# A change to a kernel

A Trainium2 kernel in Tile for eight cores. Each change is traced through the code before it is run; then its result is given, and at the end why.

## The inputs

From the reference program:

~~~python
D_MODEL = 1024
BATCH = 1
SEQ = 256
DEPTH = 2
HEAD_DIM = 64
ROPE_THETA = 10000.0
Q_BLOCK = 128
NORM_EPS = 1e-6
NEG_INF = -1e30
NSA_HEADS = 8
NSA_GROUPS = 2
NSA_HPG = NSA_HEADS // NSA_GROUPS
CMP_LEN = 32
CMP_STRIDE = 16
CMP_HIDDEN = 256
SEL_LEN = 64
SEL_TOPN = 16
WINDOW = 512
FORCE_SCORE = 1e4
RET_HEADS = 4
RET_QK_DIM = 64
RET_V_DIM = 128
RET_CHUNK = 128
FOX_HEADS = 8
D_FF = 2816
N_EXPERTS = 8
TOP_K = 2
D_FF_EXPERT = 3584
N_DENSE = (DEPTH + 1) // 2
N_MOE = DEPTH // 2
NSA_Q = NSA_HEADS * HEAD_DIM
NSA_KV = NSA_GROUPS * HEAD_DIM
RET_QK = RET_HEADS * RET_QK_DIM
RET_V = RET_HEADS * RET_V_DIM
FOX_W = FOX_HEADS * HEAD_DIM
IN_SPLITS = (NSA_Q, NSA_KV, NSA_KV, NSA_KV, NSA_KV, NSA_KV, NSA_KV, 3 * NSA_HEADS,
             RET_QK, RET_QK, RET_V, RET_V,
             FOX_W, FOX_W, FOX_W, FOX_HEADS,
             3 * D_MODEL)
D_IN = sum(IN_SPLITS)
kernel_name = 'hybrid_nsa_retention_fox_moe_block'
_drawn_inputs = setup_float32
def setup_float32(seed: int = 0) -> dict:
    key = jax.random.key(0)
    keys = iter(jax.random.split(key, 32))
    def nrm(shape, scale):
        return jax.random.normal(next(keys), shape, jnp.float32) * scale
    D = D_MODEL
    L_dh = CMP_LEN * HEAD_DIM
    return {
        'x': nrm((BATCH, SEQ, D), 1.0),
        'c': nrm((BATCH, D), 1.0),
        'ada_w': nrm((DEPTH, D, 6 * D), 0.5 * D ** -0.5),
        'ada_b': nrm((DEPTH, 6 * D), 0.02),
        'norm_mix': 1.0 + nrm((DEPTH, D), 0.02),
        'norm_ffn': 1.0 + nrm((DEPTH, D), 0.02),
        'w_in': nrm((DEPTH, D, D_IN), D ** -0.5),
        'cmp_k_pe': nrm((DEPTH, CMP_LEN, HEAD_DIM), 0.1),
        'cmp_k_w1': nrm((DEPTH, L_dh, CMP_HIDDEN), L_dh ** -0.5),
        'cmp_k_w2': nrm((DEPTH, CMP_HIDDEN, HEAD_DIM), CMP_HIDDEN ** -0.5),
        'cmp_v_pe': nrm((DEPTH, CMP_LEN, HEAD_DIM), 0.1),
        'cmp_v_w1': nrm((DEPTH, L_dh, CMP_HIDDEN), L_dh ** -0.5),
        'cmp_v_w2': nrm((DEPTH, CMP_HIDDEN, HEAD_DIM), CMP_HIDDEN ** -0.5),
        'fox_f_bias': 3.0 + nrm((DEPTH, FOX_HEADS), 0.5),
        'w_read_nsa': nrm((DEPTH, NSA_Q, D), NSA_Q ** -0.5),
        'w_read_ret': nrm((DEPTH, RET_V, D), RET_V ** -0.5),
        'w_read_fox': nrm((DEPTH, FOX_W, D), FOX_W ** -0.5),
        'w_out': nrm((DEPTH, D, D), D ** -0.5),
        'ffn_w1': nrm((N_DENSE, D, D_FF), D ** -0.5),
        'ffn_w3': nrm((N_DENSE, D, D_FF), D ** -0.5),
        'ffn_w2': nrm((N_DENSE, D_FF, D), D_FF ** -0.5),
        'router_w': nrm((N_MOE, D, N_EXPERTS), D ** -0.5),
        'moe_w1': nrm((N_MOE, N_EXPERTS, D, D_FF_EXPERT), D ** -0.5),
        'moe_w3': nrm((N_MOE, N_EXPERTS, D, D_FF_EXPERT), D ** -0.5),
        'moe_w2': nrm((N_MOE, N_EXPERTS, D_FF_EXPERT, D), D_FF_EXPERT ** -0.5),
        'final_norm': 1.0 + nrm((D,), 0.02),
    }
def setup_float32(seed=0):
    import zlib
    import numpy as np
    out = dict(_drawn_inputs(seed))
    spreads = {}
    factors = {'norm_mix': 4.91,
     'norm_ffn': 3.58,
     'cmp_k_pe': 8.0,
     'cmp_k_w2': 2.843,
     'cmp_v_pe': 6.912,
     'final_norm': 2.804}
    for name, (base, spread) in spreads.items():
        noise = np.random.default_rng([zlib.crc32(name.encode()), seed]).standard_normal(out[name].shape)
        drawn = base * np.exp(spread * noise) if base else spread * noise
        out[name] = __import__('jax').numpy.asarray(drawn.astype(out[name].dtype))
    for name, factor in factors.items():
        out[name] = (out[name] * factor).astype(out[name].dtype)
    return out
def setup_inputs():
    return {k: jnp.asarray(v).astype(jnp.bfloat16) for k, v in setup_float32(0).items()}
~~~

## The kernel

This version passes the check below. Parts that the changes do not touch are left out, as marked.

~~~python
import math
import numpy as np
import ml_dtypes
import concourse.bass as bass
from concourse import mybir
BF = mybir.dt.bfloat16
F32 = mybir.dt.float32
H = mybir.dt.float16
U16 = mybir.dt.uint16
ALU = mybir.AluOpType
ACTF = mybir.ActivationFunctionType
AX = mybir.AxisListType
# ... lines 13 to 40 left out
def _tables():
# ... lines 42 to 63 left out
    cs = np.zeros((128, 4, 256), np.float32)
    for q in range(2):
        cs[:, 2 * q] = np.cos(ang)
        cs[:, 2 * q + 1] = np.sin(ang)
    cs[64:, 2], cs[64:, 3] = 1.0, 0.0
    t["cs"] = cs
# ... lines 70 to 75 left out
    dec = np.zeros((4, 2, 128, 2, 128), np.float32)
    for h in range(4):
        lg = math.log(1.0 - 2.0 ** (-5.0 - h))
        for qh in range(2):
            for kh in range(2):
                d0 = (qh * 128 + i[None, :]) - (kh * 128 + i[:, None])
                dec[h, qh, :, kh] = np.where(d0 >= 0, np.exp(np.maximum(d0, 0) * lg), 0.0) * 0.125
    t["dec"] = dec.reshape(1024, 256)
    return t
def kernel(tc, ins, outs):
# ... lines 86 to 88 left out
    pid = nc.partition_id()
    ORDERED = {pe.engine, dve.engine, act.engine}
    SYNC = mybir.DependencyInfo(mybir.DependencyClass.Sync, mybir.DependencyReason.DATA)
    with (
        tc.sbuf_pool(name="cst", bufs=1) as cp,
# ... lines 94 to 97 left out
    ):
# ... lines 99 to 101 left out
        def load(out, in_, split=1):
            n = out.shape[1]
            for q in range(split):
                z = slice(q * n // split, (q + 1) * n // split)
                i = sp.dma_start(out=out if split == 1 else out[:, z], in_=in_ if split == 1 else in_[:, z])
# ... lines 107 to 112 left out
        for nm, n in (("TM", TMW), ("KV", 128), ("A", 128), ("B", 128), ("C", 128), ("E", 64)):
            OFF[nm], o_ = o_, o_ + 16 * n
        for nm, n in (("k1", 8192), ("v1", 8192), ("k2", 256), ("v2", 256), ("RG", 2048), ("MG", 6144), ("rd", 2048), ("rr", 1024), ("wo", 2048)):
# ... lines 116 to 118 left out
        def wt(nm, shape, l):
            return rp.tile(shape, BF, name=f"{nm}_{l}", offset=OFF[nm])
        def PS(dt=F32):
            _cnt[0] += 1
            w = 512 if dt == F32 else 1024
            return pp.tile([128, w], dt, name=f"ps{_cnt[0]}", tag="ps")
        def mm(out, lhsT, rhs, start, stop):
            return pe.matmul(out, lhsT=lhsT, rhs=rhs, start=start, stop=stop)
        def warm(n):
            p = PS()
            for _ in range(n):
                mm(p[:, 0:256], identb, identb_t[:, 2:4, :], True, True)
# ... lines 131 to 134 left out
        rows = cp.tile([128, 128], BF, name="rows")
# ... lines 136 to 147 left out
        identb_t = cp.tile([128, 4, 128], BF, name="cbt")
# ... lines 149 to 155 left out
        act.dma_start(out=rows[24:25, :], in_=ins["final_norm"][:].unsqueeze(0))
        for l in range(2):
            for q, nm in enumerate(("cmp_k_pe", "cmp_v_pe")):
                b = 32 + l * 32 + q * 16
                act.dma_start(out=rows[b : b + 16, :], in_=ins[nm][l].rearrange("(j h) d -> j (h d)", h=2))
        xs = cp.tile([128, 2, 128], BF, name="xs")
        act.dma_start(out=xs[:], in_=ins["x"][0].rearrange("(j p) d -> p j d", p=128))
        identf = cp.tile([128, 128], F32, name="identf")
        act.dma_start(out=identf[:], in_=T["identf"][:, :])
        identh_t = cp.tile([128, 128], H, name="identh")
        act.dma_start(out=identh_t[:], in_=T["ch"][:, :])
        identh = identh_t[:]
        Rmf = cp.tile([128, 128], F32, name="Rmf")
        cs = cp.tile([128, 4, 256], F32, name="cs")
        U = cp.tile([128, 256], H, name="U")
        iota1 = cp.tile([128, 256], H, name="iota1")
        cmt = cp.tile([128, 2, 16], F32, name="cm")
        dec = cp.tile([128, 256], F32, name="dec")
        fb = cp.tile([128, 2], BF, name="fb")
        rw = cp.tile([128, 8, 8], BF, name="rw")
        def load_tables():
            load(cs[:], T["cs"][:, :, :])
            load(Rmf[:], T["Rm"][:, :])
            load(U[:], T["U"][:, :])
            load(fb[:], ins["fox_f_bias"][:, :].rearrange("l o -> o l").to_broadcast([128, 2]))
        def load_tables2():
            load(cmt[:], T["cm"][:, :, :])
            load(dec[:], T["dec"][bass.ds(pid * 128, 128), :])
        nhalf = cp.tile([128, 2], F32, name="nhalf")
        pool.memset(nhalf[:], -0.5)
        rt = PS(BF)
# ... lines 187 to 198 stand in the diff
        xT = ap.tile([128, 256], F32, name="xT", tag="xT", bufs=2)
        dve.tensor_copy(xT[:], xp[:, 0:256])
        th = tp.tile([128, 8], F32, name="thc")
        act.activation(th[:], cols[:, 0:8], ACTF.Tanh, scale=0.5)
        sc2 = tp.tile([128, 8], F32, name="sc2")
        dve.scalar_tensor_tensor(sc2[:], in0=th[:], scalar=1.0, in1=cols[:, 0:8], op0=ALU.add, op1=ALU.mult)
        scb = cp.tile([128, 8], H, name="scb")
        dve.tensor_scalar(scb[:], in0=sc2[:], scalar1=0.5, scalar2=None, op0=ALU.mult)
        _ag = [0]
        def allgather(mine, w, pool_=None, tag=None, bufs=1):
            _ag[0] += 1
            ev = (pool_ or ap).tile([128, 8, w], H, name=f"ev{_ag[0]}", tag=tag or f"ev{_ag[0]}", bufs=bufs)
# ... lines 211 to 218 left out
        def mod_mm(l, mine):
            w = ada[l]
            p = PS()
# ... lines 222 to 224 left out
            dve.tensor_tensor(mine.bitcast(F32), in0=p[:, 0:6], in1=cols[:, 8 + 6 * l : 14 + 6 * l], op=ALU.add)
        def mod_fin(l, ev):
            g = cp.tile([128, 48], F32, name="modg")
            dve.tensor_copy(g[:].rearrange("p (r c) -> p r c", c=6), ev.bitcast(F32))
            m = cp.tile([128, 8], F32, name=f"mod{l}")
            dve.tensor_copy(m[:, 0:6], g[:].rearrange("p (j s) -> p j s", s=8)[:, :, bass.ds(pid, 1)].rearrange("p j o -> p (j o)"))
            for q, (c, nrm) in enumerate(((1, 20 + l), (4, 22 + l))):
                dve.scalar_tensor_tensor(
                    m[:, 6 + q : 7 + q], in0=m[:, c : c + 1], scalar=1.0, in1=cols[:, nrm : nrm + 1], op0=ALU.add, op1=ALU.mult
                )
            sh = cp.tile([128, 2, 8], H, name=f"sh{l}")
            dve.tensor_copy(sh[:, 0, :], g[:, 0:8])
            dve.tensor_tensor(sh[:, 1, :], in0=g[:, 0:8], in1=sh[:, 0, :], op=ALU.subtract)
            sh2 = cp.tile([128, 8], F32, name=f"shf{l}")
            dve.tensor_copy(sh2[:], g[:, 24:32])
            mods[l], shs[l] = m, (sh, sh2)
        modp = cp.tile([128, 12], H, name="modp")
        mod_mm(0, modp[:])
        mod_fin(0, allgather(modp[:], 12, cp)[:])
        def send_x(x, gsc, sh, low=False):
            w = PW + 258 if low else PW
            pay = ap.tile([128, w], H, name=f"pay{_ag[0]}", tag="pay")
            sq = tp.tile([128, 256], BF, name="sq")
            act.activation(sq[:], x[:], ACTF.Square)
            dve.tensor_scalar(pay[:, 0:256], in0=x[:], scalar1=gsc, scalar2=None, op0=ALU.mult)
            if low:
                dve.scalar_tensor_tensor(pay[:, PW : PW + 256], in0=x[:], scalar=gsc, in1=pay[:, 0:256], op0=ALU.mult, op1=ALU.subtract)
            if sh is not None:
                pool.tensor_copy(pay[:, 256:257], sh)
                if low:
                    pool.tensor_tensor(pay[:, PW + 256 : PW + 257], in0=sh, in1=pay[:, 256:257], op=ALU.subtract)
# ... lines 256 to 259 left out
            p = PS()
# ... lines 261 to 264 left out
        def get_rstd(ev):
            ss = tp.tile([128, 2], F32, name="ss")
            dve.tensor_reduce(
                ss[:], in_=ev[:, :, 258:262].bitcast(F32).rearrange("p r j -> p j r"), axis=AX.X, op=ALU.add
            )
            v = tp.tile([128, 2], F32, name="var")
            dve.tensor_scalar(v[:], in0=ss[:], scalar1=1.0 / 1024, scalar2=EPS, op0=ALU.mult, op1=ALU.add)
# ... lines 272 to 274 left out
        def rstd_row(r):
            p = PS()
            for j in range(2):
                mm(p[:, j * 128 : (j + 1) * 128], r[:, j : j + 1].to_broadcast([128, 128]), identf[:], True, True)
            rx = tp.tile([128, 257], F32, name="rx")
            pool.memset(rx[:, 256:257], 1.0)
            act.copy(rx[:, 0:256], p[:, 0:256])
            return rx
        W = {}
        def load_in(l):
            src = ins["w_in"]
            g64 = (pid // 4) * 64
            hr = pid // 2
            def new(nm, n):
                W[nm] = wt(nm, [128, 8, n], l)
                return W[nm]
            def ld(w, c, s, n):
                load(w[:, :, c : c + n], src[l, :, s].rearrange("(k p) f -> p k f", p=128), 1 if n < 128 else 2)
            w = new("TM", TMW)
            ld(w, 320, slice(1280, 1304), 24)
            ld(w, 344, slice(4376, 4384), 8)
            ld(w, 0, bass.ds(896 + g64, 64), 64)
# ... lines 297 to 311 stand in the diff
            w = new("E", 64)
            ld(w, 0, bass.ds(1304 + hr * 64, 64), 64)
        def load_cmp(l):
            for q, nm in enumerate("kv"):
                w1 = wt(nm + "1", [128, 16, 256], l)
                v = ins[f"cmp_{nm}_w1"][l].rearrange("(j p) h -> p j h", p=128)
# ... lines 318 to 321 left out
        def load_read(l):
            hr = pid // 2
            w = wt("RG", [128, 8, 128], l)
            load(w[:], ins["w_in"][l, :, bass.ds(2328 + hr * 128, 128)].rearrange("(k p) f -> p k f", p=128), 2)
            W["RG"] = w
            w = wt("MG", [128, 8, 384], l)
            for j in range(3):
                load(
                    w[:, :, j * 128 : (j + 1) * 128],
                    ins["w_in"][l, :, bass.ds(4384 + j * 1024 + pid * 128, 128)].rearrange("(k p) f -> p k f", p=128),
# ... lines 332 to 342 left out
        def mixing(l, ev, x, m):
# ... lines 344 to 346 left out
            def wcol(nm, c=0):
                return lambda k: w[nm][:, k, c : c + 128]
            def proj(lhs, low=False, lo=0):
                p = PS()
                for k in range(8):
                    mm(p[lo:128, 0:257], lhs(k), ev[:, k, 0:257], k == 0, k == 7 and not low)
                if low:
                    for k in range(8):
                        mm(p[lo:128, 0:257], lhs(k), ev[:, k, PW : PW + 257], False, k == 7)
                return p
            def evac(p, rx, lo=0):
                t = tt_()
                dve.tensor_tensor(t[lo:128], in0=p[lo:128, 0:257], in1=rx[lo:128], op=ALU.mult)
                return t
            half = bass.ds((pid % 2) * 128, 128)
            bp = PS()
            for k in range(8):
                mm(bp[:, 0:TMW], sh[:, 0, k : k + 1].to_broadcast([128, 128]), TM[:, k, :], k == 0, False)
                mm(bp[:, 320:TMW], sh[:, 1, k : k + 1].to_broadcast([128, 128]), TM[:, k, 320:TMW], False, k == 7)
            bias_tm = tp.tile([128, TMW], F32, name="btm")
            act.copy(bias_tm[:], bp[:, 0:TMW])
            r = get_rstd(ev)
            vt = ap.tile([128, 2, 320], H, name=f"vt{l}", tag="vt")
            zg = tp.tile([128, 2, 32], F32, name="zg")
            def tmproj(j):
                p = PS()
                for k in range(8):
                    mm(p[:, 0:TMW], ev[:, k, j * 128 : (j + 1) * 128], TM[:, k, :], k == 0, False)
                    mm(p[:, 320:TMW], ev[:, k, PW + j * 128 : PW + (j + 1) * 128], TM[:, k, 320:TMW], False, k == 7)
                return p
            def zgate(j, p):
                dve.scalar_tensor_tensor(
                    zg[:, j, :], in0=p[:, 320:352], scalar=r[:, j : j + 1], in1=bias_tm[:, 320:352], op0=ALU.mult, op1=ALU.add
                )
            def vtok(j, p):
                dve.scalar_tensor_tensor(
                    vt[:, j, :], in0=p[:, 0:320], scalar=r[:, j : j + 1], in1=bias_tm[:, 0:320], op0=ALU.mult, op1=ALU.add
                )
            def rot(t, z):
# ... lines 386 to 394 stand in the diff
                act.copy(rbs[z], p[z, 256:257])
                return rbs
            def rope_b(p, rbs, c, z):
                b = rab("rb")
                dve.scalar_tensor_tensor(b[z], in0=p[z, 0:256], scalar=rbs[z], in1=cs[z, c + 1, :], op0=ALU.add, op1=ALU.mult)
                return b
            def rope_o(a, b, nm, eng, z):
                o = tp.tile([128, 256], F32, name="q" + nm)
                eng.tensor_tensor(o[z], in0=a[z], in1=b[z], op=ALU.add)
                return o
            al, hi_ = slice(0, 128), slice(64, 128)
# ... lines 406 to 442 stand in the diff
            def hid_b(hvt, nm):
                hv, t = hvt
                u = tp.tile([128, 2, 15], F32, name="cu" + nm)
                dve.scalar_tensor_tensor(u[:], in0=t[:], scalar=1.0, in1=hv[:], op0=ALU.add, op1=ALU.mult)
                f = tp.tile([128, 2, 15], F32, name="cf" + nm)
                dve.tensor_scalar(f[:], in0=u[:], scalar1=0.5, scalar2=None, op0=ALU.mult)
                s = tp.tile([128, 2, 30], H, name="cs" + nm)
                split(s, f[:], 15)
                return s
            def scores(q, k, fox=False):
                S = PS()
                mm(S[:, 0:128], q[:, 0:128], k[:, 0:128], True, False)
                mm(S[:, 128:384], q[:, 128:256], k[:, 0:256], False, False)
                if fox:
                    for h in range(2):
                        mm(S[:, 0:128], lneg[:, h, 0:1].to_broadcast([128, 128]), U[:, 0:128], False, False)
                        mm(S[:, 128:384], lneg[:, h, 0:1].to_broadcast([128, 128]), U[:, 0:256], False, False)
                        mm(S[:, 256:384], lneg[:, h, 1:2].to_broadcast([128, 128]), U[:, 0:128], False, False)
                mm(S[:, 0:128], identb, cmask, False, False)
                mm(S[:, 256:384], identb, cmask, False, True)
                return S
            def smax(S):
                mx = tp.tile([128, 2], F32, name="mx", bufs=2)
                dve.reduce_max(mx[:, 0:1], in_=S[:, 0:128], axis=AX.X)
                dve.reduce_max(mx[:, 1:2], in_=S[:, 128:384], axis=AX.X)
                nm = tp.tile([128, 2], F32, name="nm", bufs=2)
                dve.tensor_scalar(nm[:], in0=mx[:], scalar1=-0.125, scalar2=None, op0=ALU.mult)
                return nm
            def sexp(S, nm):
                P = tp.tile([128, 384], H, name="P", bufs=3)
                sm = tp.tile([128, 2], F32, name="sm", bufs=3)
# ... lines 474 to 489 stand in the diff
                mm(PT[:, 0:128], P[:, 0:128], D[:, 0, :], True, True)
                mm(PT[:, 128:256], P[:, 128:256], D[:, 1, :], True, True)
                mm(PT[:, 256:384], P[:, 256:384], D[:, 1, :], True, True)
                return PT
            def ptcopy(PT):
                pt = tp.tile([128, 384], H, name="pt", bufs=2)
                act.copy(pt[:], PT[:, 0:384])
                return pt
# ... lines 498 to 525 stand in the diff
            )
            fabs = tp.tile([128, 2], F32, name="fabs")
            dve.scalar_tensor_tensor(fabs[:], in0=fz[:], scalar=-1.0, in1=fz[:], op0=ALU.mult, op1=ALU.max)
            gz = tp.tile([128, 2, 3], F32, name="gz")
            dve.tensor_copy(
                gz[:], zg[:, :, 0:24].rearrange("p j (g h) -> p j g h", h=8)[:, :, :, bass.ds(pid, 1)].rearrange("p j g o -> p j (g o)")
            )
            gth = tp.tile([128, 2, 3], F32, name="gth")
            fe = tp.tile([128, 2], F32, name="fe")
            act.activation(fe[:], fabs[:], ACTF.Exp, scale=-1.0)
            act.activation(gth[:], gz[:], ACTF.Tanh, scale=0.5)
            fl = tp.tile([128, 2], F32, name="fl")
# ... lines 538 to 556 stand in the diff
            dve.tensor_tensor(fd[:], in0=fl[:], in1=fmin[:], op=ALU.subtract)
            ln8 = tp.tile([128, 2], F32, name="ln8")
            dve.tensor_scalar(ln8[:], in0=fd[:], scalar1=8.0, scalar2=None, op0=ALU.mult)
# ... lines 560 to 624 stand in the diff
            dve.reduce_max(cmx[:], in_=sc[:], axis=AX.X)
            sd = tp.tile([128, 2, 15], F32, name="sd")
            dve.tensor_tensor(sd[:], in0=sc[:], in1=cmx[:].unsqueeze(2).to_broadcast([128, 2, 15]), op=ALU.subtract)
            Pc = tp.tile([128, 2, 15], F32, name="Pc")
            act.activation(Pc[:], sd[:], ACTF.Exp, scale=0.125)
            st = tp.tile([128, 6], F32, name="bst")
            dve.bn_stats(st[:], o[:, 0:128])
# ... lines 632 to 634 left out
            dve.tensor_scalar(ve[:], in0=mv[:, 1:2], scalar1=EPS, scalar2=None, op0=ALU.add)
            rs = tp.tile([128, 1], F32, name="rrs")
            pool.tensor_tensor(rs[:], in0=ve[:], in1=nhalf[:, 0:1], op=ALU.pow)
            vcp = PS()
            for ht in range(2):
                for q in range(2):
                    mm(vcp[0:15, 0:64], hv[:, ht, q * 15 : q * 15 + 15], w["v2"][:, ht, :], ht + q == 0, ht + q == 2)
            vc = tp.tile([15, 64], H, name="vc")
            act.copy(vc[:], vcp[0:15, 0:64])
            Of = PS()
            values(ptfox, vt[:, :, 128:192], Of[64:128], True, True)
            values(ptwin, vt[:, :, 64:128], On[0:64], False, False)
# ... lines 647 to 651 left out
            dve.tensor_tensor(crg[:], in0=crc[:], in1=gate[:, :, 0], op=ALU.mult)
            crv = tp.tile([128, 2], F32, name="crv")
            dve.tensor_tensor(crv[:], in0=crg[:], in1=cmt[:, :, 15], op=ALU.mult)
            Pn = tp.tile([128, 2, 15], H, name="Pn")
            dve.tensor_tensor(Pn[:], in0=Pc[:], in1=crv[:].unsqueeze(2).to_broadcast([128, 2, 15]), op=ALU.mult)
            PTc = PS()
            for j in range(2):
                mm(PTc[0:15, j * 128 : (j + 1) * 128], Pn[:, j, :], identh, True, True)
            ptc = tp.tile([15, 256], H, name="ptc")
            act.copy(ptc[:], PTc[0:15, 0:256])
            pay = ap.tile([128, 384], H, name=f"payo{l}", tag="payo")
            tF = evac(pF, rx)
# ... lines 664 to 666 left out
            dve.tensor_scalar(zF[:], in0=tF[:, half], scalar1=0.5, scalar2=hb[:], op0=ALU.mult, op1=ALU.add)
            hF = tp.tile([128, 128], F32, name="hF")
            act.activation(hF[:], zF[:], ACTF.Tanh)
            oc = tp.tile([128, 128], H, name="oc")
            dve.tensor_scalar(oc[:], in0=o[:, 0:128], scalar1=mv[:, 0:1], scalar2=rs[:], op0=ALU.subtract, op1=ALU.mult)
            sF = tp.tile([128, 128], F32, name="sF")
            dve.scalar_tensor_tensor(sF[:], in0=hF[:], scalar=1.0, in1=zF[:], op0=ALU.add, op1=ALU.mult)
            mm(On[0:64, 0:256], vc[:], ptc[:], False, True)
            OrT = PS()
            mm(OrT[:, 0:128], oc[:], identh, True, True)
            dve.tensor_copy(pay[64:128, 0:256], Of[64:128, 0:256])
            act.copy(pay[0:64, 0:256], On[0:64, 0:256])
            dve.tensor_tensor(pay[:, 256:384], in0=OrT[:, 0:128], in1=sF[:], op=ALU.mult)
            pM = [proj(wcol("MG", 0))]
            evo = allgather(pay[:], 384, tag="evo")
            pM += [proj(wcol("MG", 128 * j)) for j in (1, 2)]
            mg = ap.tile([128, 268], H, name=f"mgd{l}", tag="mgd")
            if l == 0:
                mod_mm(1, mg[:, 256:268])
            warm(4)
            G = tp.tile([128, 3, 256], F32, name="G")
            for j in range(3):
                t = evac(pM[j], rx)
                hb = tp.tile([128, 1], F32, name="hb", bufs=2)
                dve.tensor_scalar(hb[:], in0=t[:, 256:257], scalar1=0.5, scalar2=None, op0=ALU.mult)
                act.activation(G[:, j, :], t[:, 0:256], ACTF.Tanh, bias=hb[:], scale=0.5)
                if j:
                    dve.tensor_scalar(G[:, j - 1, :], in0=G[:, j - 1, :], scalar1=0.5, scalar2=0.5, op0=ALU.mult, op1=ALU.add)
            dve.tensor_scalar(G[:, 2, :], in0=G[:, 2, :], scalar1=0.5, scalar2=0.5, op0=ALU.mult, op1=ALU.add)
            rd, rr_w, wo = w["rd"], w["rr"], w["wo"]
            parts = []
            for j, (lo, hi) in enumerate(((0, 64), (0, 0), (64, 128))):
                p = PS()
# ... lines 700 to 702 left out
                else:
                    for h in range(8):
                        mm(p[:, 0:256], rd[lo:hi, h, :], evo[lo:hi, h, 0:256], h == 0, h == 7)
# ... lines 706 to 708 left out
                if j == 1:
                    s01 = rab("s01")
                    dve.tensor_tensor(s01[:], in0=parts[0][:], in1=parts[1][:], op=ALU.add)
            dve.tensor_tensor(mg[:, 0:256], in0=s01[:], in1=parts[2][:], op=ALU.add)
            wm = 268 if l == 0 else 256
            evm = allgather(mg[:, 0:wm], wm, tag="e4", bufs=3)
            warm(12)
            p = PS()
            for k in range(8):
                mm(p[:, 0:256], wo[:, k, :], evm[:, k, 0:256], k == 0, k == 7)
            xn = ap.tile([128, 256], F32, name=f"xm{l}", tag="xT", bufs=2)
# ... lines 720 to 726 stand in the diff
        _depth[0] = 4
        m = mods[0]
        ev = send_x(xT, m[:, 6:7], m[:, 0:1], True)
        f13 = wt("f13", [128, 8, 2, 352], 0)
        for q in range(2):
            load(f13[:, :, q, :], ins["ffn_w1" if q == 0 else "ffn_w3"][0].rearrange("(k p) f -> p k f", p=128), 4)
# ... lines 733 to 748 left out
        def load_chunk(off, c, nm="mc", ld=load):
            w1 = rp.tile([128, 2, 8, 256], BF, name=f"{nm}1_{c}", offset=off)
            w2 = rp.tile([128, 2, 1024], BF, name=f"{nm}2_{c}", offset=off + 8192)
            for q in range(2):
                ld(w1[:, q], w13v[q][:, :, c * 256 : c * 256 + 256], 2)
            ld(w2[:], w2m[:, 2 * c : 2 * c + 2, :], 2)
# ... lines 755 to 758 left out
        with tc.manual_schedule(engines=ORDERED):
            warm(14)
            r = get_rstd(ev)
            rx = None
            evu = [ap.tile([128, 8, 256], H, name=f"evu{t}", tag="e4", bufs=3) for t in range(3)]
            us = []
            for t in range(3):
                n = 128 if t < 2 else 96
                ts = []
                for q in range(2):
                    p = PS()
                    for k in range(8):
                        mm(p[0:n, 0:257], f13[:, k, q, t * 128 : t * 128 + n], ev[:, k, 0:257], k == 0, k == 7)
                    if rx is None:
                        rx = rstd_row(r)
                    s = tt_("ft")
                    dve.tensor_tensor(s[0:n], in0=p[0:n, 0:257], in1=rx[0:n], op=ALU.mult)
                    ts.append(s)
                    if q == 0:
# ... lines 778 to 780 left out
                        act.activation(z[0:n], s[0:n, 0:256], ACTF.Identity, bias=hb[0:n], scale=0.5)
                        h = rab("fh")
                        act.activation(h[0:n], z[0:n], ACTF.Tanh)
                a = tt_("fa")
                dve.scalar_tensor_tensor(a[0:n, 0:256], in0=h[0:n], scalar=1.0, in1=z[0:n], op0=ALU.add, op1=ALU.mult)
                u = ap.tile([128, 256], H, name=f"fu{t}")
                if n < 128:
                    pool.memset(u[n:128], 0.0)
                dve.scalar_tensor_tensor(u[0:n], in0=ts[1][0:n, 0:256], scalar=ts[1][0:n, 256:257], in1=a[0:n, 0:256], op0=ALU.add, op1=ALU.mult)
# ... lines 790 to 800 left out
            warm(12)
            p = PS()
# ... lines 803 to 806 left out
            x2 = ap.tile([128, 256], F32, name="x2", tag="xT", bufs=2)
            dve.scalar_tensor_tensor(x2[:], in0=p[:, 0:256], scalar=m[:, 5:6], in1=x1[:], op0=ALU.mult, op1=ALU.add)
        chunks += [load_chunk(slots[NR + 1], NR + 1)]
        m = mods[1]
        ev = send_x(x2, m[:, 6:7], m[:, 0:1], True)
        with tc.manual_schedule(engines=ORDERED):
            x3, _ = mixing(1, ev, x2, m)
# ... lines 814 to 817 left out
        lb = PS()
        for k in range(8):
            mm(lb[:, 0:8], ev[:, k, 256:257].to_broadcast([128, 128]), rw[:, k, :], k == 0, False)
            mm(lb[:, 0:8], ev[:, k, PW + 256 : PW + 257].to_broadcast([128, 128]), rw[:, k, :], False, k == 7)
        lbs = tp.tile([128, 8], F32, name="lbs")
        act.copy(lbs[:], lb[:, 0:8])
        gw = tp.tile([128, 2], F32, name="gw")
        mk = tp.tile([128, 2], H, name="mk")
        mkf = tp.tile([128, 2], F32, name="mkf")
        for j in range(2):
            p = PS()
# ... lines 829 to 832 left out
            dve.scalar_tensor_tensor(lg[:], in0=p[:, 0:8], scalar=r[:, j : j + 1], in1=lbs[:], op0=ALU.mult, op1=ALU.add)
            m8 = tp.tile([128, 8], F32, name="m8", bufs=2)
            dve.max(m8[:], lg[:])
            own = lg[:, bass.ds(pid, 1)]
            dve.tensor_tensor(mkf[:, j : j + 1], in0=own, in1=m8[:, 1:2], op=ALU.is_ge)
            dd = tp.tile([128, 2], F32, name="dd", bufs=2)
            dve.tensor_tensor(dd[:, 0:1], in0=own, in1=m8[:, 0:1], op=ALU.subtract)
            dve.tensor_tensor(dd[:, 1:2], in0=m8[:, 1:2], in1=m8[:, 0:1], op=ALU.subtract)
            ee = tp.tile([128, 2], F32, name="ee", bufs=2)
            act.activation(ee[:], dd[:], ACTF.Exp)
            de = tp.tile([128, 1], F32, name="de", bufs=2)
            dve.tensor_scalar(de[:], in0=ee[:, 1:2], scalar1=1.0, scalar2=None, op0=ALU.add)
# ... lines 845 to 850 left out
        pc = PS()
# ... lines 852 to 858 left out
        Dg = tp.tile([128, 2, 128], H, name="Dg")
        for j in range(2):
            dve.tensor_scalar(Dg[:, j, :], in0=identh, scalar1=gw[:, j : j + 1], scalar2=None, op0=ALU.mult)
        ht = ap.tile([128, 2, 1024], H, name="ht", tag="e4", bufs=3)
        for j in range(2):
            p = PS(H)
            for k in range(8):
                pe.transpose(p[:, k * 128 : (k + 1) * 128], ev[:, k, j * 128 : (j + 1) * 128], identh)
            if j == 0:
                act.activation(ht[:, j, :], p[:], ACTF.Copy, scale=r[:, j : j + 1])
            else:
                dve.tensor_scalar(ht[:, j, :], in0=p[:], scalar1=r[:, j : j + 1], scalar2=None, op0=ALU.mult)
        sh2 = shs[1][1]
        x3s = ap.tile([128, 2, 256], H, name="x3s")
        pool.tensor_copy(x3s[:, 0, :], x3[:])
        pool.tensor_tensor(x3s[:, 1, :], in0=x3[:], in1=x3s[:, 0, :], op=ALU.subtract)
        Dg2 = tp.tile([128, 128], H, name="Dg2")
        pool.tensor_scalar(Dg2[:], in0=identh, scalar1=m[:, 5:6], scalar2=None, op0=ALU.mult)
        fp_ = PS()
        mm(fp_[:, 0:128], cols[:, 24:25].to_broadcast([128, 128]), identf[:], True, True)
        fnb = tp.tile([128, 128], F32, name="fnb")
        act.copy(fnb[:], fp_[:, 0:128])
        part = ap.tile([128, 8, 256], H, name="part", tag="e4", bufs=3)
        def expert(s0, n, get, first):
            sel = tp.tile([128, 2, CAP], H, name="sel", tag="sel")
# ... lines 884 to 888 left out
            hg = tp.tile([128, 8, CAP], H, name="hg", tag="hg")
            for q in range(2):
                p = PS()
                for k in range(4):
                    for j in range(2):
                        kk = 4 * q + k
                        mm(p[:, k * n : (k + 1) * n], ht[:, j, kk * 128 : (kk + 1) * 128], sel[:, j, 0:n], j == 0, j == 1)
                dve.tensor_tensor(
                    hg[:, 4 * q : 4 * q + 4, 0:n],
                    in0=p[:, 0 : 4 * n].rearrange("p (k n) -> p k n", n=n),
                    in1=sh2[:, 4 * q : 4 * q + 4].unsqueeze(2).to_broadcast([128, 4, n]),
                    op=ALU.add,
                )
            sp_ = PS()
            for j in range(2):
                mm(sp_[0:n, j * 128 : (j + 1) * 128], sel[:, j, 0:n], Dg[:, j, :], True, True)
            sg = tp.tile([128, 256], H, name="sg", tag="sg")
            act.copy(sg[0:n], sp_[0:n, 0:256])
            acc = [PS(), PS()]
# ... lines 908 to 912 left out
            for c in range(NCH):
                w1, w2 = get(c)
                p = PS()
# ... lines 916 to 921 left out
                act.activation(h[:, 0 : 2 * n], p[:, 0 : 2 * n], ACTF.Silu)
                u = tp.tile([128, 2, CAP], H, name="eu", tag="eu", bufs=2)
# ... lines 924 to 931 left out
            ob = ap.tile([128, 1024], H, name="ob", tag="evo")
            act.copy(ob[0:n, 0:512], acc[0][0:n])
            dve.tensor_copy(ob[0:n, 512:1024], acc[1][0:n])
            for q in range(4):
                p = PS()
# ... lines 937 to 940 left out
                src = p[:].rearrange("p (k c) -> p k c", k=2)
                if not first:
                    dve.tensor_tensor(dst, in0=src, in1=dst, op=ALU.add)
                elif q % 2 == 0:
                    act.copy(dst, src)
                else:
                    dve.tensor_copy(dst, src)
        expert(0, CAP, lambda c: chunks[c], True)
        red = ap.tile([128, 8, 256], H, name="red", tag="e4", bufs=3)
# ... lines 950 to 953 left out
        warm(8)
        p = PS()
        pay = ap.tile([128, 260], H, name="payf", tag="pay")
        for j in range(2):
            jc = slice(j * 128, (j + 1) * 128)
# ... lines 959 to 979 left out
~~~

## The check

Each version is built for the chip and then run in the instruction-level simulator with its race detector on. The run must end, and the outputs must be finite and agree with the reference within bounds. A version can fail by a data race, a semaphore race, a deadlock, NaN or inf, wrong values, a read of memory that it has not written, or a refusal by the build. The simulator fills memory that was never written with NaN and refuses most reads of bytes that still belong to an earlier tile. Tile gives a tile its slot at its first write; tiles of one tag take their slots in the order in which the code first writes them, while other ready work may be reordered; a deadlock over slots is found when the kernel is built.

## Change 1, to the kernel above

~~~diff
--- before.py
+++ after.py
@@ -187,12 +187,8 @@
         pe.transpose(rt[:, 0:128], rows[:], identb)
         colsb = cp.tile([128, 128], BF, name="colsb")
         dve.tensor_copy(colsb[:], rt[:, 0:128])
-        colsw = cp.tile([128, 128], BF, name="colsw")
-        pes = (colsb, colsw)
         cols = cp.tile([128, 32], F32, name="cols")
         act.copy(cols[:], rt[:, 0:32])
-        for h in range(2):
-            pool.tensor_copy(colsw[64 * h : 64 * h + 64, :], colsb[64 - 64 * h : 128 - 64 * h, :])
         xp = PS(BF)
         for j in range(2):
             pe.transpose(xp[:, j * 128 : (j + 1) * 128], xs[:, j, :], identb)
@@ -297,15 +293,17 @@
             ld(w, 64, bass.ds(1152 + g64, 64), 64)
             ld(w, 128, bass.ds(3864 + pid * 64, 64), 64)
             ld(w, 192, bass.ds(1816 + hr * 128, 128), 128)
+            w = new("A", 128)
+            ld(w, 0, bass.ds(pid * 64, 64), 64)
+            ld(w, 64, bass.ds(2840 + pid * 64, 64), 64)
+            if l == 0:
+                load_tables()
+            w = new("B", 128)
+            ld(w, 0, bass.ds(768 + g64, 64), 64)
+            ld(w, 64, bass.ds(3352 + pid * 64, 64), 64)
             w = new("KV", 128)
             ld(w, 0, bass.ds(512 + g64, 64), 64)
             ld(w, 64, bass.ds(640 + g64, 64), 64)
-            w = new("A", 128)
-            ld(w, 0, bass.ds(pid * 64, 64), 64)
-            ld(w, 64, bass.ds(2840 + pid * 64, 64), 64)
-            w = new("B", 128)
-            ld(w, 0, bass.ds(768 + g64, 64), 64)
-            ld(w, 64, bass.ds(3352 + pid * 64, 64), 64)
             w = new("C", 128)
             ld(w, 0, bass.ds(1024 + g64, 64), 64)
             ld(w, 64, bass.ds(1560 + hr * 64, 64), 64)
@@ -386,9 +384,9 @@
                 p = PS()
                 mm(p[z, 0:257], Rmf[z, z], t[z, :], True, True)
                 return p
-            def rope_a(t, c, z):
+            def rope_a(t, c, z, eng=pool):
                 a = rab("ra")
-                dve.scalar_tensor_tensor(a[z], in0=t[z, 0:256], scalar=t[z, 256:257], in1=cs[z, c, :], op0=ALU.add, op1=ALU.mult)
+                eng.scalar_tensor_tensor(a[z], in0=t[z, 0:256], scalar=t[z, 256:257], in1=cs[z, c, :], op0=ALU.add, op1=ALU.mult)
                 return a
             def rope_s(p, z):
                 rbs = tp.tile([128, 1], F32, name="rbs", bufs=2)
@@ -406,37 +404,46 @@
             def split(dst, src, n):
                 dve.tensor_copy(dst[:, :, 0:n], src)
                 dve.tensor_tensor(dst[:, :, n : 2 * n], in0=src, in1=dst[:, :, 0:n], op=ALU.subtract)
-            def blocks(src, h0, nm, peoff):
-                bf_ = tp.tile([128, 16, 15], F32, name="blf" + nm, tag="blf", bufs=2)
-                for hf in range(2):
-                    ps_ = slice(hf * 64, hf * 64 + 64)
-                    v = src[h0 : h0 + 64, :]
-                    i0 = v[:, 0:240].rearrange("p (n j h) -> p j n h", h=2, j=8)[:, :, :, hf]
-                    i1 = v[:, 16:256].rearrange("p (n j h) -> p j n h", h=2, j=8)[:, :, :, hf]
-                    for q, ii in enumerate((i0, i1)):
-                        pool.tensor_tensor(
-                            bf_[ps_, q * 8 : q * 8 + 8, :],
-                            in0=ii,
-                            in1=pes[hf * 64 != h0][h0 : h0 + 64, peoff + q * 8 : peoff + q * 8 + 8].unsqueeze(2).to_broadcast([64, 8, 15]),
-                            op=ALU.add,
-                        )
-                return bf_
-            def blksplit(bf_, nm):
-                blk = tp.tile([128, 16, 30], H, name="blk" + nm)
-                split(blk, bf_[:], 15)
-                return blk
-            def hid_mm(blk, nm):
+            def pairs(src, h0, nm, eng):
+                x2 = tp.tile([128, 2, 256], H, name="x2" + nm)
+                z = slice(h0, h0 + 64)
+                o0, o1 = slice(0, 64), slice(64, 128)
+                own, oth = (o0, o1) if h0 == 0 else (o1, o0)
+                so, st_ = (0, 1) if h0 == 0 else (1, 0)
+                act.copy(x2[own, 0, 0 : 256 - so], src[z, so:256])
+                act.copy(x2[oth, 0, 0 : 256 - st_], src[z, st_:256])
+                eng.tensor_tensor(x2[own, 1, 0 : 256 - so], in0=src[z, so:256], in1=x2[own, 0, 0 : 256 - so], op=ALU.subtract)
+                if h0 == 0:
+                    eng.tensor_tensor(x2[oth, 1, 0:255], in0=src[z, 1:256], in1=x2[own, 0, 1:256], op=ALU.subtract)
+                else:
+                    eng.tensor_tensor(x2[oth, 1, 1:256], in0=src[z, 1:256], in1=x2[own, 0, 0:255], op=ALU.subtract)
+                    first = tp.tile([128, 1], H, name="first")
+                    eng.tensor_copy(first[z], src[z, 0:1])
+                    eng.tensor_tensor(x2[oth, 1, 0:1], in0=src[z, 0:1], in1=first[z], op=ALU.subtract)
+                return x2
+            def hid_bias(nm, peoff):
+                p = PS()
+                for ht in range(2):
+                    for j in range(16):
+                        mm(p[:, ht : ht + 1], w[nm + "1"][:, j, ht * 128 : ht * 128 + 128], colsb[:, peoff + j : peoff + j + 1], j == 0, j == 15)
+                b = tp.tile([128, 2], F32, name="hbias" + nm)
+                act.copy(b[:], p[:, 0:2])
+                return b
+            def hid_mm(x2, nm):
                 h = PS()
                 for ht in range(2):
                     for j in range(16):
-                        mm(h[:, ht * 32 : ht * 32 + 30], w[nm + "1"][:, j, ht * 128 : ht * 128 + 128], blk[:, j, :], j == 0, j == 15)
+                        mm(h[:, ht * 32 : ht * 32 + 30], w[nm + "1"][:, j, ht * 128 : ht * 128 + 128], x2[:, :, 2 * j : 2 * j + 225 : 16], j == 0, j == 15)
                 return h
-            def hid_a(h, nm):
+            def hid_a(h, nm, hb_):
                 hp = h[:, 0:64].rearrange("p (t n) -> p t n", n=32)
                 lo = tp.tile([128, 2, 15], F32, name="cl" + nm)
                 act.copy(lo[:], hp[:, :, 15:30])
                 hv = tp.tile([128, 2, 15], F32, name="ch" + nm)
-                dve.tensor_tensor(hv[:], in0=hp[:, :, 0:15], in1=lo[:], op=ALU.add)
+                for ht in range(2):
+                    dve.scalar_tensor_tensor(
+                        hv[:, ht], in0=hp[:, ht, 0:15], scalar=hb_[:, ht : ht + 1], in1=lo[:, ht], op0=ALU.add, op1=ALU.add
+                    )
                 t = tp.tile([128, 2, 15], F32, name="ct" + nm)
                 act.activation(t[:], hv[:], ACTF.Tanh, scale=0.5)
                 return hv, t
@@ -474,16 +481,16 @@
                 act.activation(P[:, 0:128], S[:, 0:128], ACTF.Exp, bias=nm[:, 0:1], scale=0.125, accum_out=sm[:, 0:1])
                 act.activation(P[:, 128:384], S[:, 128:384], ACTF.Exp, bias=nm[:, 1:2], scale=0.125, accum_out=sm[:, 1:2])
                 return P, sm
-            def diag(sm, g):
+            def diag(sm, g, eng=dve):
                 rc = tp.tile([128, 2], F32, name="rc", bufs=2)
                 dve.reciprocal(rc[:], sm[:])
                 if g is not None:
                     rg_ = tp.tile([128, 2], F32, name="rgt", bufs=2)
-                    dve.tensor_tensor(rg_[:], in0=rc[:], in1=gate[:, :, g], op=ALU.mult)
+                    eng.tensor_tensor(rg_[:], in0=rc[:], in1=gate[:, :, g], op=ALU.mult)
                     rc = rg_
                 D = tp.tile([128, 2, 128], H, name="D", bufs=2)
                 for j in range(2):
-                    dve.tensor_scalar(D[:, j, :], in0=identh, scalar1=rc[:, j : j + 1], scalar2=None, op0=ALU.mult)
+                    eng.tensor_scalar(D[:, j, :], in0=identh, scalar1=rc[:, j : j + 1], scalar2=None, op0=ALU.mult)
                 return D
             def ptrans(P, D):
                 PT = PS()
@@ -498,28 +505,19 @@
             def values(pt, v, O, first, last):
                 mm(O[:, 0:256], v[:, 0, :], pt[:, 0:256], first, False)
                 mm(O[:, 128:256], v[:, 1, :], pt[:, 256:384], False, last)
-            warm(12)
+            hbk = hid_bias("k", 32 + l * 32)
+            hbv = hid_bias("v", 48 + l * 32)
+            warm(16)
+            pT0 = tmproj(0)
             pA = proj(wcol("A"), True)
             rx = rstd_row(r)
-            pB = proj(wcol("B"), True)
+            zgate(0, pT0)
+            pT1 = tmproj(1)
             tA = evac(pA, rx)
             aA = rope_a(tA, 2, al)
+            pB = proj(wcol("B"), True)
+            zgate(1, pT1)
             rA = rot(tA, al)
-            sA = rope_s(rA, al)
-            pT0 = tmproj(0)
-            tB = evac(pB, rx)
-            bA = rope_b(rA, sA, 2, al)
-            qA = rope_o(aA, bA, "A", dve, al)
-            aB = rope_a(tB, 2, al)
-            rB = rot(tB, al)
-            sB = rope_s(rB, al)
-            pT1 = tmproj(1)
-            zgate(0, pT0)
-            bB = rope_b(rB, sB, 2, al)
-            kB = rope_o(aB, bB, "B", dve, al)
-            vtok(0, pT0)
-            pKV = proj(wcol("KV"), True)
-            zgate(1, pT1)
             fz = tp.tile([128, 2], F32, name="fz")
             dve.tensor_scalar(
                 fz[:], in0=zg[:, :, 24:32][:, :, bass.ds(pid, 1)].rearrange("p j o -> p (j o)"), scalar1=fb[:, l : l + 1], scalar2=None, op0=ALU.add
@@ -538,19 +536,26 @@
             act.activation(fl[:], fe[:], ACTF.Ln, bias=1.0)
             fmin = tp.tile([128, 2], F32, name="fmin")
             dve.tensor_scalar(fmin[:], in0=fz[:], scalar1=0.0, scalar2=None, op0=ALU.min)
-            vtok(1, pT1)
-            Ssel = scores(qA[0:64], kB[0:64])
+            sA = rope_s(rA, al)
+            vtok(0, pT0)
+            bA = rope_b(rA, sA, 2, al)
+            tB = evac(pB, rx)
+            aB = rope_a(tB, 2, al)
+            pKV = proj(wcol("KV"), True)
+            qA = rope_o(aA, bA, "A", dve, al)
+            rB = rot(tB, al)
+            sB = rope_s(rB, al)
+            pC = proj(wcol("C"), True)
             tKV = evac(pKV, rx)
             aK = rope_a(tKV, 2, al)
+            bB = rope_b(rB, sB, 2, al)
+            kB = rope_o(aB, bB, "B", dve, al)
             rK = rot(tKV, al)
             sK = rope_s(rK, al)
-            pC = proj(wcol("C"), True)
-            msel = smax(Ssel)
-            Psel = sexp(Ssel, msel)
+            Ssel = scores(qA[0:64], kB[0:64])
+            vtok(1, pT1)
             bK = rope_b(rK, sK, 2, al)
             kv = rope_o(aK, bK, "K", dve, al)
-            bfk = blocks(kv, 0, "k", 32 + l * 32)
-            bfv = blocks(kv, 64, "v", 48 + l * 32)
             gate = tp.tile([128, 2, 3], F32, name="gate")
             dve.tensor_scalar(gate[:], in0=gth[:], scalar1=0.5, scalar2=0.5, op0=ALU.mult, op1=ALU.add)
             fd = tp.tile([128, 2], F32, name="fd")
@@ -560,65 +565,67 @@
             lneg = tp.tile([128, 2, 2], H, name="lneg")
             dve.tensor_copy(lneg[:, 0, :], ln8[:])
             dve.tensor_tensor(lneg[:, 1, :], in0=ln8[:], in1=lneg[:, 0, :], op=ALU.subtract)
-            Sfox = scores(qA[64:128], kB[64:128], fox=True)
             tC = evac(pC, rx)
             aC = rope_a(tC, 0, al)
+            Sfox = scores(qA[64:128], kB[64:128], fox=True)
+            msel = smax(Ssel)
+            bk = pairs(kv, 0, "k", dve)
+            Psel = sexp(Ssel, msel)
             rC = rot(tC, al)
             sC = rope_s(rC, al)
             pE = proj(lambda k: w["E"][:, k, :], False, 64)
-            Dsel = diag(Psel[1], 1)
-            PTsel = ptrans(Psel[0], Dsel)
+            bv = pairs(kv, 64, "v", pool)
+            mfox = smax(Sfox)
             bC = rope_b(rC, sC, 0, al)
             kC = rope_o(aC, bC, "C", dve, al)
-            bk = blksplit(bfk, "k")
-            mfox = smax(Sfox)
-            ptsel = ptcopy(PTsel)
+            hk_ = hid_mm(bk, "k")
             Pfox = sexp(Sfox, mfox)
-            hk_ = hid_mm(bk, "k")
+            Dsel = diag(Psel[1], 1, pool)
             Swin = scores(qA[0:64], kC[0:64])
             tE = evac(pE, rx, 64)
             aE = tp.tile([128, 128], F32, name="aE")
-            dve.scalar_tensor_tensor(aE[hi_], in0=tE[hi_, half], scalar=tE[hi_, 256:257], in1=cs[hi_, 0, half], op0=ALU.add, op1=ALU.mult)
+            pool.scalar_tensor_tensor(aE[hi_], in0=tE[hi_, half], scalar=tE[hi_, 256:257], in1=cs[hi_, 0, half], op0=ALU.add, op1=ALU.mult)
+            hkt = hid_a(hk_, "k", hbk)
             rE = rot(tE, hi_)
             sE = rope_s(rE, hi_)
-            hkt = hid_a(hk_, "k")
-            bv = blksplit(bfv, "v")
-            On = PS()
-            values(ptsel, vt[:, :, 0:64], On[0:64], True, False)
             hv_ = hid_mm(bv, "v")
+            PTsel = ptrans(Psel[0], Dsel)
+            ptsel = ptcopy(PTsel)
             mwin = smax(Swin)
             Pwin = sexp(Swin, mwin)
+            hk = hid_b(hkt, "k")
+            Dfox = diag(Pfox[1], None, pool)
             bE = tp.tile([128, 128], F32, name="bE")
             dve.scalar_tensor_tensor(bE[hi_], in0=rE[hi_, half], scalar=sE[hi_], in1=cs[hi_, 1, half], op0=ALU.add, op1=ALU.mult)
             qE = tp.tile([128, 128], F32, name="qE")
             dve.tensor_tensor(qE[hi_], in0=aE[hi_], in1=bE[hi_], op=ALU.add)
-            hk = hid_b(hkt, "k")
-            I = PS()
-            for kh in range(2):
-                mm(I[:, kh * 128 : kh * 128 + 128], kC[hi_, kh * 128 : kh * 128 + 128], qE[hi_], True, True)
             kcp = PS()
             for ht in range(2):
                 for q in range(2):
                     mm(kcp[0:64, 0:15], w["k2"][:, ht, :], hk[:, ht, q * 15 : q * 15 + 15], ht + q == 0, ht + q == 2)
             kc = tp.tile([64, 15], F32, name="kc")
             act.copy(kc[:], kcp[0:64, 0:15])
-            hvt = hid_a(hv_, "v")
-            im = tp.tile([128, 256], H, name="im")
-            dve.tensor_tensor(im[:], in0=I[:, 0:256], in1=dec[:], op=ALU.mult)
-            Dfox = diag(Pfox[1], None)
+            hvt = hid_a(hv_, "v", hbv)
             pF = proj(wcol("RG"))
+            I = PS()
+            for kh in range(2):
+                mm(I[:, kh * 128 : kh * 128 + 128], kC[hi_, kh * 128 : kh * 128 + 128], qE[hi_], True, True)
+            On = PS()
+            values(ptsel, vt[:, :, 0:64], On[0:64], True, False)
             PTfox = ptrans(Pfox[0], Dfox)
             Sc = PS()
             for j in range(2):
                 mm(Sc[:, j * 16 : j * 16 + 15], qA[0:64, j * 128 : (j + 1) * 128], kc[:], True, True)
+            hv = hid_b(hvt, "v")
+            Dwin = diag(Pwin[1], 2)
+            im = tp.tile([128, 256], H, name="im")
+            dve.tensor_tensor(im[:], in0=I[:, 0:256], in1=dec[:], op=ALU.mult)
+            PTwin = ptrans(Pwin[0], Dwin)
+            ptwin = ptcopy(PTwin)
+            ptfox = ptcopy(PTfox)
             o = PS()
             for kh in range(2):
                 mm(o[:, 0:128], im[:, kh * 128 : kh * 128 + 128], vt[:, kh, 192:320], kh == 0, kh == 1)
-            ptfox = ptcopy(PTfox)
-            Dwin = diag(Pwin[1], 2)
-            PTwin = ptrans(Pwin[0], Dwin)
-            ptwin = ptcopy(PTwin)
-            hv = hid_b(hvt, "v")
             sc = tp.tile([128, 2, 15], F32, name="sc")
             dve.tensor_tensor(sc[:], in0=Sc[:, 0:32].rearrange("p (j n) -> p j n", n=16)[:, :, 0:15], in1=cmt[:, :, 0:15], op=ALU.add)
             cmx = tp.tile([128, 2], F32, name="cmx")
@@ -720,7 +727,6 @@
             dve.scalar_tensor_tensor(xn[:], in0=p[:, 0:256], scalar=m[:, 2:3], in1=x[:], op0=ALU.mult, op1=ALU.add)
             return xn, evm
         load_in(0)
-        load_tables()
         load_cmp(0)
         load_tables2()
         load_read(0)
~~~

### Trace

1. Hunks in order.
   - Setup: `colsw`, `pes` and its two Pool copies go. `colsb` stays.
   - `load_in`: order becomes TM, A, tables (layer 0), B, KV, C, E.
   - `rope_a`: runs on Pool.
   - `blocks`/`blksplit` become `pairs`, `hid_bias` and a strided `hid_mm`. New tags are `x2k`, `x2v`, `first`, `hbiask`, `hbiasv`.
   - `hid_a` adds a bias pointer scalar. `diag` gains `eng`.
   - The body of `mixing` is reordered over PSUM tag `ps` and the SBUF tags behind `rab`, `tt_`, `rbs`, `rc`, `rgt`, `D`, `pt`.
   - `load_tables()` leaves the tail.

2. Setup. The only visible reader of `pes` was `blocks`, which is removed. `colsb` is fully written by `dve.tensor_copy(colsb[:], rt[:, 0:128])` before any `hid_bias`. No dangling name remains.

3. Loads. `OFF` is filled by its own loop, so A=128, B=128 and KV=128 keep their offsets whatever the call order. `load_tables` is defined before `load_in`, and `load_in(0)` precedes the first mixing, so `cs`, `Rmf`, `U`, `fb` are written once. At l=1 the branch is skipped and the `cp` tiles persist. The body that throttles `load` is left out.

4. Is the position-encoding bias the same quantity? Row b+j of `rows` is `"(j h) d -> j (h d)"`, so after the transpose column b+j holds pe[2j+h, d] at partition 64h+d. The base b is 32+32l for k and 48+32l for v, matching `32 + l * 32` and `48 + l * 32`. Weight block j is `"(j p) h -> p j h"`, with partition p also 64h+d. The product over j=0..15 is thus w1ᵀ·pe. Both operands are bf16 and the output is fp32. The swapped copy was only needed for elementwise adds on shifted halves.

5. PSUM in `hid_bias`. Column 0 runs j=0..15 and finishes, then column 1 starts with `j == 0`. That start clears the bank's written bits but not its data, as the Trainium skill's PSUM page says, so column 0 keeps its sum. `act.copy(b[:], p[:, 0:2])` reads only those two columns.

6. `pairs(kv, 0, "k", dve)`. Here own=0:64, oth=64:128, so=0, st_=1. High half: own[t]=src[t] for t=0..255, oth[t]=src[t+1] for t=0..254. Low half: own subtracts itself; oth[t]=src[t+1]−own[t+1]. All written ranges line up. oth column 255 is unwritten in both parts.

7. `pairs(kv, 64, "v", pool)`. Here own=64:128, oth=0:64, so=1, st_=0. own[t]=src[t+1] for t=0..254, oth[t]=src[t] for t=0..255. Low oth at t=1..255 is src[t]−own[t−1], and own[t−1] is the rounded src[t]. Token 0 goes through `first[z]`, written just above on 64:128. Both halves mean the same as for k: lower partitions token t, upper partitions t+1.

8. Does `hid_mm` read an unwritten column? The slice `2 * j : 2 * j + 225 : 16` gives for j=0 columns 0..224, for j=7 14..238, for j=15 30..254. Each has 15 elements; 254 is the last. Column 255 is never touched. Element (j, n) is token 16n+2j+h, the same token the old `"p (n j h)"` view chose. The rhs [128,2,15] feeds 30 output columns, high then low, so `hp[:, :, 0:15]` and `15:30` keep their meaning.

9. Operands for new engines. Pool's `rope_a`, `aE`, `diag` and `pairs` take `t`, `cs`, `rc`, `gate`, `identh`, `kv`, `x2`: all SBUF, so the ban on GpSimd reaching PSUM is respected. The DVE subtractions in `pairs` have both inputs at partition 0, so the different-quadrant hang named in the Trainium skill's VectorE page does not arise. In `hid_a` only `in0` is PSUM; `lo` and `hb_` are SBUF. The skill does not list which Pool builders include `scalar_tensor_tensor`; that stays a modest build risk.

10. Can Pool's software cores read stale neighbours? `first[z]` is written and read on 64:128 by the same cores, and `rg_` likewise. Other `x2` reads follow Activation writes, where Tile emits waits.

11. PSUM slots. Live banks by hand: pT0, pA, rstd, then pT1, then pB and rA, about four or five. `vtok(0)`, `bA`, `tB` free three before pKV, rB, pC. At Sfox, pT1 is already freed by `vtok(1, pT1)`, and pC by `tC`. Late: pF, I, On, PTfox, Sc, PTwin live together is six, before `im` and the copies are counted. At Of only pF, On, o plus a transient remain. No allocation awaits a later PE instruction if eight banks serve the tag; the pool's line is left out.

12. `pt` has bufs=2 and now runs sel, win, fox. The third, `ptfox`, needs `ptsel` released; `values(ptsel, ...)` is earlier on PE. `D` with bufs=2: `Dwin` needs `Dsel`'s slot, freed by `PTsel`, earlier. `rbs` with bufs=2: each scalar is used before two more are made. `mx`/`nm`: `mwin` follows `Psel`'s exponent. All of these drain.

13. Does `rab` stall? Order of first writes: aA, bA, aB, aK, bB, bK. Before `kB` three are live: aB, aK, bB. A shared tag of two slots would lock, since bB would need kB, which needs bB. Three slots suffice, as do separate names. The helper's line is left out, so no fault can be rested on it. Separately, `parts[0]`, `parts[1]` and `s01` coexist, though whether parts come from `rab` is unprinted.

14. Order of producers. `zgate` 0 and 1 precede `fz`; `lneg` precedes `Sfox`; `gate` precedes `Dsel`; `hk` precedes `kcp`; `On` starts with `ptsel`, continues with `ptwin`, ends with `vc`. Its start comes before every other write to that bank, so accumulation holds.

15. Space: two 1920-byte groups (two `blf`, two `blk`) and `colsw` leave; two 1024-byte `x2` and small tiles enter. It shrinks.

16. Weighing. No certain fault was found. The riskiest new access is the strided read of `x2` beside unwritten column 255, closed by `2 * j + 225`, whose last element is 254. Unprinted `rab` slots and Pool's support for the three-operand form leave some doubt. The forecast is a pass.

Verdict before the run: it passes the check (chance of passing: 79 in 100).

### Result

The version was refused by the build.

~~~text
ValueError: I-509: Engine Pool is invalid for TensorScalarPtr instruction. Must be DVE. A scalar_tensor_tensor runs only on the Vector engine (DVE), and the compiler refuses the program. Use nc.vector.scalar_tensor_tensor
~~~

## Trying a fix

The message says that a `scalar_tensor_tensor`, named there as a TensorScalarPtr instruction, was issued on Pool, and that only DVE may run it. Step 9 raised this as a modest build risk without settling it. The change set it off at two printed places: `rope_a` now takes `eng=pool` by default, and every printed call (`aA`, `aB`, `aK`, `aC`) uses that default; `aE` calls `pool.scalar_tensor_tensor` directly. The repair needs the sum and the product in forms that Pool takes. `Dg2` in the passing kernel already runs a Pool `tensor_scalar` with a per-partition scalar, and Pool `tensor_tensor` is used there too. Splitting each call in two keeps the work on Pool, as the change intended; moving it back to DVE would drop that.

~~~diff
--- before.py
+++ after.py
@@ -387,5 +387,6 @@
             def rope_a(t, c, z, eng=pool):
                 a = rab("ra")
-                eng.scalar_tensor_tensor(a[z], in0=t[z, 0:256], scalar=t[z, 256:257], in1=cs[z, c, :], op0=ALU.add, op1=ALU.mult)
+                eng.tensor_scalar(a[z], in0=t[z, 0:256], scalar1=t[z, 256:257], scalar2=None, op0=ALU.add)
+                eng.tensor_tensor(a[z], in0=a[z], in1=cs[z, c, :], op=ALU.mult)
                 return a
             def rope_s(p, z):
@@ -585,5 +586,6 @@
             tE = evac(pE, rx, 64)
             aE = tp.tile([128, 128], F32, name="aE")
-            pool.scalar_tensor_tensor(aE[hi_], in0=tE[hi_, half], scalar=tE[hi_, 256:257], in1=cs[hi_, 0, half], op0=ALU.add, op1=ALU.mult)
+            pool.tensor_scalar(aE[hi_], in0=tE[hi_, half], scalar1=tE[hi_, 256:257], scalar2=None, op0=ALU.add)
+            pool.tensor_tensor(aE[hi_], in0=aE[hi_], in1=cs[hi_, 0, half], op=ALU.mult)
             hkt = hid_a(hk_, "k", hbk)
             rE = rot(tE, hi_)
~~~

No printed `scalar_tensor_tensor` remains on Pool. The intermediate sum is fp32 and stays in `a` or `aE`, so no tile is added and the order of first writes is unchanged. Both instructions start at the same partition, so each Pool core rereads its own partitions. The remaining risk is a fault that the refusal hid: the slot counts behind `rab` and `ps`, which are unprinted, or the new reads in `pairs` and `hid_mm`. Those were traced without a finding. Chance of passing: 77 in 100.

The patched version passed the check.

The patched version passed, so the refusal is gone and no fault hidden behind it shows in the check; it was not run on a chip. The patch cures the fault for the check, adds no order beyond the one needed and keeps this work on Pool. It gives up the fused form: `aA`, `aB`, `aK`, `aC` and `aE` each take two Pool instructions. Neither edit was tested alone.

## Why change 1 failed

The rule comes from the build's message: a `scalar_tensor_tensor` may be issued only on the Vector engine. It concerns the instruction alone, so having every operand in SBUF does not help. Before the change, `rope_a` and `aE` both used `dve.scalar_tensor_tensor`, which is what protected these lines.

On a chip. The build refuses this version, so no program exists and nothing reaches a chip.

The trace in hindsight. Step 9 went wrong. It met the right instruction, wrote "that stays a modest build risk", and moved on. For the Pool calls it tested memory placement and left Pool's support for the operation unsettled. Step 16 repeated the doubt and still ranked the `x2` read as the riskiest access.

The printed code gave a hint, though not proof: every `scalar_tensor_tensor` printed before the change is on `dve`, while Pool there issues `memset`, `tensor_copy`, `tensor_tensor` and, for `Dg2`, `tensor_scalar`. The new fused Pool calls had no precedent, whereas Pool's `tensor_scalar` in `diag` had one.

Step 13's worry over `rab` slots was conditional. The patched version keeps the order of first writes of the `rab` tiles and passed, so that worry named no second fault. The byte counts of step 15 and the `x2` indices of steps 6 to 8 recount correctly.

To carry over. When a change moves an operation from the Vector engine to Pool, check that Pool accepts that instruction at all, apart from where its operands live: `scalar_tensor_tensor` is refused there, while `tensor_tensor` and pointer-scalar `tensor_scalar` built in this kernel.
